# A change to a kernel

A Trainium2 kernel in raw Bass. Each change is traced through the code before it is run; then its result is given, and at the end why.

## The inputs

From the reference program:

~~~python
D_MODEL = 1024
BATCH = 1
SEQ = 256
DEPTH = 2
CTX_LEN = 256
GRID_W = 64
GLA_HEADS = 4
GLA_KEY = D_MODEL // 2
GLA_VAL = D_MODEL
GLA_DK = GLA_KEY // GLA_HEADS
GLA_DV = GLA_VAL // GLA_HEADS
GLA_GATE_RANK = 16
GLA_TAU = 16.0
GLA_CHUNK = 64
MLA_HEADS = D_MODEL // 128
MLA_Q_RANK = 3 * D_MODEL // 8
MLA_KV_RANK = D_MODEL // 4
MLA_NOPE = 128
MLA_ROPE = 64
MLA_V = 128
MLA_SCALE = (MLA_NOPE + MLA_ROPE) ** -0.5
ROPE_F = MLA_ROPE // 4
ROPE_BASE = 10000.0
Q_BLOCK = 128
CONV_CH = D_MODEL
CONV_WIDTH = 31
D_FF = 128 * ((8 * D_MODEL // 3 + 127) // 128)
FFN_CONV_WIDTH = 3
DN_ALPHA = (2.0 * DEPTH) ** 0.25
DN_BETA = (8.0 * DEPTH) ** -0.25
NORM_EPS = 1e-6
IN_SPLITS = (GLA_KEY, GLA_KEY, GLA_VAL, GLA_VAL, GLA_GATE_RANK, GLA_GATE_RANK,
             MLA_Q_RANK, MLA_KV_RANK, MLA_ROPE, 2 * CONV_CH, 3 * D_MODEL)
N_IN = sum(IN_SPLITS)
N_MIXERS = 4
HEAD_DIM = 64
N_HEADS = D_MODEL // HEAD_DIM
ROT_DIM = HEAD_DIM // 4
ROPE_THETA = 500000.0
N_HEADS_DIL = 8
def setup_inputs(seed=0):
    out = dict(first_inputs(seed))
    for name, value in second_inputs(seed + 1).items():
        if name != "x":
            out[name + "_2"] = value
    return out
def setup_inputs(seed=0):
    import zlib
    import numpy as np
    out = dict(_drawn_inputs(seed))
    spreads = {}
    factors = {'ctx': 7.696,
     'c_ctx': 4.781,
     'b_ada': 5.178,
     'b_in': 8.0,
     'gla_wa_f': 8.0,
     'gla_ba_f': 8.0,
     'gla_wa_b': 8.0,
     'gla_ba_b': 8.0,
     'gla_norm_g': 8.0,
     'mla_q_norm': 8.0,
     'mla_kv_norm': 8.0,
     'mla_wuq': 8.0,
     'mla_wukv': 3.214,
     'mla_wo': 2.933,
     'conv_db': 8.0,
     'conv_ln_g': 8.0,
     'conv_ln_b': 8.0,
     'ffn_db': 8.0,
     'g_ple_2': 7.563}
    for name, (base, spread) in spreads.items():
        noise = np.random.default_rng([zlib.crc32(name.encode()), seed]).standard_normal(out[name].shape)
        drawn = base * np.exp(spread * noise) if base else spread * noise
        out[name] = __import__('jax').numpy.asarray(drawn.astype(out[name].dtype))
    for name, factor in factors.items():
        out[name] = (out[name] * factor).astype(out[name].dtype)
    return out
~~~

## The kernel

This version passes the check below. Parts that the changes do not touch are left out, as marked.

~~~python
import math
from contextlib import ExitStack
import numpy as np
import concourse.bass as bass
from concourse import mybir
F32 = mybir.dt.float32
F32R = mybir.dt.float32r
U8 = mybir.dt.uint8
I32 = mybir.dt.int32
ALU = mybir.AluOpType
ACT = mybir.ActivationFunctionType
AX = mybir.AxisListType.X
# ... lines 13 to 36 left out
C_Q, C_K, C_V, C_R, C_GR, C_CQ, C_CKV, C_KR, C_CA, C_CG, C_BG = (
    0, 512, 1024, 2048, 3072, 3104, 3488, 3744, 3808, 4832, 5856)
def shape_constants():
    i = np.arange(P)
    cols, at = ([], []), {}
    def add(name, m, late=0):
        at[name] = (late, sum(c.shape[1] for c in cols[late]), m.shape[1])
# ... lines 44 to 67 left out
    masks = []
    for s in LEVELS:
        same = (i[:, None] // (2 * s)) == (i[None, :] // (2 * s))
        late = (i // s) % 2 == 1
        masks += [same & ~late[:, None] & late[None, :], same & late[:, None] & ~late[None, :]]
# ... lines 73 to 83 left out
    return (np.concatenate(cols[0], 1), np.concatenate(cols[1], 1),
            np.concatenate(masks, 1).astype(np.float32), at)
def vector_rows(a):
# ... lines 87 to 89 left out
    for l in range(2):
        b = a["b_in"][l]
        for name, c0, n in (("bq", C_Q, 512), ("bk", C_K, 512), ("br", C_R, 1024), ("bcq", C_CQ, 384),
# ... lines 93 to 107 left out
class Plan:
    def __init__(self):
# ... lines 110 to 115 left out
        self.units, self.unit_at, self.split_after = [], {}, {}
# ... lines 117 to 130 left out
    def tiles(self, name, n):
        self.reserve(name, n)
        for j in range(n):
            self.place(self.first[name] + j)
    def gemm(self, name, chunks, split=lambda i: False, after=lambda j: None, done=0, total=0):
        if not done:
            self.reserve(name, total or sum(ends for _, ends in chunks))
            self.chunk0[name] = len(self.chunk_at)
        t = self.first[name] + done
        for i, (loads, ends) in enumerate(chunks):
            c = len(self.loads)
            if split(i):
                for j in range(ends):
                    self.unit_at[t + j] = len(self.units)
                    self.units.append((t + j, c, j))
                self.split_after[c] = len(self.units)
            self.loads.append(loads)
            self.chunk_at.append(None)
            for j in range(ends):
                self.place(t)
                t += 1
                if j == ends - 1:
                    self.chunk_at[c] = self.signals["gemm"]
                after(j)
            if not ends:
                self.signals["gemm"] += 1
                self.chunk_at[c] = self.signals["gemm"]
# ... lines 158 to 182 left out
def build(nc, a, consts, late_consts, masks, const_at, out):
    W = a
    base = (nc.sbuf_base + 63) // 64 * 64
    limit = nc.sbuf_usable_end
    def new(name, shape, at, dt=F32):
        size = (int(np.prod(shape[1:])) * (1 if dt == U8 else 4) + 63) // 64 * 64
        assert at + size <= limit, (name, at + size - limit)
        return nc.alloc_sbuf_tensor_at(name, list(shape), dt, offset=at), at + size
# ... lines 191 to 198 left out
    for name, ap in rows:
        where[name] = r0
        n, did = ap.shape[0], 0
# ... lines 202 to 212 left out
    RAW, CN, MK, VEC, MOD, CT, SC, RSC, GR, ST, TA, td_at = area(
        at, ("wring", [P, RING, CHUNK]), ("consts", [P, consts.shape[1]]), ("level_masks", [P, masks.shape[1]], U8),
        ("vectors", [P, NG * P]), ("mod", [P, 2, 48, 2]), ("c_cols", [P, 2, KD]), ("silu_c", [P, KD, 2]), ("row_scale", [P, 4]),
        ("gate_rank", [P, 512]), ("stats", [P, 2, 4]), ("tmp_act", [P, 4, 512]))
    TD, t_at = area(td_at, ("tmp_dve", [P, 4, 512]))
# ... lines 218 to 251 left out
    MOL, MOH, _ = area(s_at, ("mla_out_lo", [P, KD, 512], F32R), ("mla_out_hi", [P, KD, 512], F32R))
    XD = nc.dram_tensor("x_kept", (P, KD * 512), F32).ap()
    def weight_slot(name, hi_at, lo_at):
        return [area(at, (f"{name}_{part}", [P, KD, P], F32R))[0][:, :, :]
                for part, at in (("hi", hi_at), ("lo", lo_at))]
    SLOTS = {0: (WH[:, 0, :, :], WL[:, 0, :, :]), 1: (WH[:, 1, :, :], WL[:, 1, :, :]),
             12: (WH1[:, 0, :, :], WL1[:, 0, :, :]), 13: (WH1[:, 1, :, :], WL1[:, 1, :, :])}
    for name, slot_no, hi_at, lo_at in (
            ("conv_gate_w0", 3, s_at + 34816, s_at + 38912), ("conv_gate_w1", 4, s_at + 43008, s_at + 47104),
            ("branch_w0", 6, base + 57344, base + 61440), ("branch_w1", 7, td_at + 4096, td_at - 8192),
            ("mix_out_w", 8, base + 49152, base + 53248), ("up_w0", 9, s_at + 24576, s_at + 28672),
            ("up_w1", 10, s_at + 32768, s_at + 36864), ("up_w2", 11, s_at + 40960, s_at + 45056)):
        SLOTS[slot_no] = weight_slot(name, hi_at, lo_at)
    OVERLAP = {0: (0, 6, 8), 1: (1, 6, 8)}
    QK, V2, C2, PTK, P2, CS, SN, _ = area(
        s_at, ("b2_qk", [P, 24, SEQ]), ("b2_v", [P, 2, 1536]), ("late_consts", [P, late_consts.shape[1]]),
        ("ple_t", [P, 2, SEQ]), ("ple_rows", [P, 2, SEQ]), ("b2_cos", [P, SEQ]), ("b2_sin", [P, SEQ]))
    HN, _ = area(s_at, ("ff_h", [P, 16, 512], F32R))
    Y, SQ2, _ = area(g_at, ("b2_y", [P, KD, SEQ]), ("b2_sq", [P, KD, SEQ]))
    PW, _ = area(b_at + KD * 1024, ("ple_add", [P, KD, SEQ]))
    B2, _ = area(b_at, ("b2_operand", [P, KD, SEQ]))
    ZS, _ = area(td_at - 8192, ("stick_z", [P, 2, 2, 384]))
    LF, _ = area(td_at, ("stick_failures", [P, 2, 2, 384]))
    XS, _ = area(t_at, ("stick_arg", [P, 2, 2, 384]))
    PD, _ = area(t_at, ("dil_probs", [P, 2, 768]))
    PDT, _ = area(g_at, ("dil_probs_t", [P, 2, 768]))
    NH, NL, _ = area(base + KD * 4096, ("narrow_hi", [P, 4, KD, P], F32R), ("narrow_lo", [P, 4, KD, P], F32R))
    AN, _ = area(base + KD * 2048, ("operand_narrow", [P, KD, 512], F32R))
    PS = nc.alloc_psum_tensor("banks", [P, BANKS, 512], F32)
    RS, RSP, EPSC = GR[:, 0:SEQ], GR[:, SEQ:512], RSC[:, 2:3]
    def hidden_lo(m):
        if m < 16:
            return LOB[:, m, :]
        return LOS[:, m - 16, :] if m < 19 else LOT[:, m - 19, :] if m < 21 else LOG[:, 0, :]
    def unit_slot(u):
        first, branch, mix_out, up, late = (pl.unit_at[pl.first[name]] for name in ("co0.0", "co0.1", "wout0", "up0", "co1.0"))
        for l, end in enumerate((first, late)):
            if key_units(l) <= u < end:
                return (0, 1, 12, 13)[(u - key_units(l)) % 4]
        if u >= late:
            v = u - late
            return 3 + v if v < 2 else 6 + v % 2 if v < 32 else 9 + v % 2
        if u < branch:
            return 3 + u - first
        if u < mix_out:
            return 6 + (u - branch) % 2
        if u < up:
            return 8 if (u - mix_out) % 2 == 0 else 6
        i = u - up
        return 9 + i if i < 3 else (i - 3) % 2
    def key_units(l):
        return pl.unit_at[pl.first[f"k{l}"] + 2 * l]
    def unit_last(u):
        t = pl.units[u][0]
        for l in range(2):
            v = pl.first[f"v{l}"]
            if v <= t < v + 8:
                return t + 1 - (t - v) % 2
        return t
    def unit_before(u):
        s = unit_slot(u)
        return max((v for v in range(u) if unit_slot(v) in OVERLAP.get(s, (s,))), default=None)
    def unit_parts(u):
        return SLOTS[unit_slot(u)]
    def conv_tile(m):
        return (m + 5) % KD
    def key_halves(l, m):
        return KH[:, m, :], KL[:, m, :]
    def query_halves(l, m):
        return KH[:, m, 0:toks(l)], KL[:, m, 0:toks(l)]
    def mix_halves(l, m):
        return (AN[:, m, SEQ:512], AN[:, m, 0:SEQ]) if l else (MXH[:, m, :], MXL[:, m, :])
    def conv_halves(l, m):
        return (COL[:, m, SEQ:512], COL[:, m, 0:SEQ]) if l else (COH[:, conv_tile(m), :], COL[:, m, :])
    def mla_halves(l, h):
        return (COH[:, h, SEQ:512], COH[:, h, 0:SEQ]) if l else (MOH[:, h, :], MOL[:, h, :])
    def out_halves(l, m):
        return (GLO[:, m, SEQ:512], GLO[:, m, 0:SEQ]) if l else (AH[:, m, :], GLO[:, m, :])
    def low_on_pool(v):
        first = pl.narrow_first["sqk"]
        return v >= first + 4 and v % 2 == 1
    def low_made(v):
        return (ev("narrow_lo_pool") if low_on_pool(v) else ev("narrow_lo"),
                sum(low_on_pool(i) == low_on_pool(v) for i in range(v + 1)))
    def cn(name, n0=0, n=None):
        late, c0, w = const_at[name]
        return (C2 if late else CN)[:, c0 + n0:c0 + (w if n is None else n0 + n)]
    def vec(name, m=0, n=1):
        return VEC[:, where[name] + m:where[name] + m + n]
    pl = Plan()
    def cols_chunk(w, c0, n=256):
        kt = w.shape[0] // P
        return [((0, kt, n), w.rearrange("(t p) n -> p t n", p=P)[:, :, c0:c0 + n])]
    def cols_phase(name, w, c0, n, split=True):
        ch = []
        for c in range(0, n, 256):
            k = min(256, n - c)
            ch.append((cols_chunk(w, c0 + c, k), k // P))
        pl.gemm(name, ch, lambda i: split)
    def value_phase(name, w, c0s, ends=2, split=True):
        pl.gemm(name, [(cols_chunk(w, c0), ends) for c0 in c0s], lambda i: split)
    def branch_phase(name, wo, win, c0, halves=range(KD)):
        for h in halves:
            pl.gemm(f"{name}.{h}", [(cols_chunk(wo if h % 2 else win, (0 if h % 2 else c0) + h // 2 * 256), 2)],
# ... lines 356 to 389 left out
    for l in range(2):
        win = W["w_in"][l]
        window[l] = [[] for _ in range(16 * len(sets[l]))]
        gap = 2 * len(sets[l])
        for m in range(KD):
            window[l][gap * m + 1 - l].append(("a", m))
            window[l][gap * m + 2 - l].insert(0, ("g", m))
        if l == 0:
            for n in range(3, 32, 6):
                window[0][n] = [("ada",), ("ada",)] + window[0][n]
                window[0][n + 3].append(("ada",))
    mixer_gemm, mixer_side = {0: (0, 1, 2), 1: (0, 1, 2, 3)}, (4, 5, 6, 7)
    def gla_tiles(l):
        pl.on("side", *mixer_side)
        for c0 in sets[l]:
            pl.tiles(f"ga{l}.{c0}.qk", 2)
            for i, (s, d) in enumerate(steps):
                pl.tiles(f"ga{l}.{c0}.{i}", 1 if s == P else 2)
            pl.tiles(f"go{l}.{c0}", 4)
            pl.tiles(f"gs{l}.{c0}", 2)
    def window_tiles(l):
        win = W["w_in"][l].rearrange("(t p) n -> p t n", p=P)
        for items in window[l]:
            for what, *of in items:
                pl.on("gemm", *mixer_gemm[l])
                if what == "ada":
                    ada_slot()
                elif what == "a":
                    m = of[0]
                    pl.gemm(f"conv{l}.{m}", [([(("pair", j), win[:, :, c + m * P:c + (m + 1) * P])
                                               for j, c in enumerate((C_CA, C_CG))], 2)])
    def mla_tiles(l):
        pl.on("side", *mixer_side)
        n_units = 16 * len(sets[l])
        def score_tiles(u):
            pl.on("side", *mixer_side[0:2])
            for j in range(2):
                pl.tiles(f"m{l}.s{u + j}", 1)
            pl.on("side", *mixer_side[2:4])
        score_tiles(0)
        for u in range(0, n_units, 2):
            for j in range(2):
                pl.tiles(f"m{l}.t{u + j}", 1)
            if u + 2 < n_units:
                score_tiles(u + 2)
            for j in range(2):
                pl.tiles(f"m{l}.v{u + j}", 1)
    for l in range(2):
# ... lines 438 to 450 stand in the diff
        pl.tiles(f"st{l}", 4)
        gla_tiles(l)
        window_tiles(l)
        pl.on("gemm", *mixer_gemm[l])
        for j in range(4):
            pl.gemm(f"r{l}.{j}", [(cols_chunk(win, C_R + 256 * j), 2)],
                    after=lambda j: None if l else ada_slot(j))
        branch_phase(f"wo{l}", W["gla_wo"][l], win, C_BG)
        cols_phase(f"cq{l}", win, C_CQ, 384, False)
        cols_phase(f"ckv{l}", win, C_CKV, 256, False)
        kr = win.rearrange("(t p) n -> p t n", p=P)[:, :, C_KR:C_KR + 64]
        pl.gemm(f"kr{l}", [([(("half", 0), kr), (("half", 1), kr)], 1)])
        pl.on("side", *mixer_side)
        pl.tiles(f"cs{l}", 2)
        pl.tiles(f"krr{l}", 1)
        pl.tiles(f"cln{l}", 2)
        pl.on("gemm", *mixer_gemm[l])
        branch_phase(f"co{l}", W["conv_wo"][l], win, C_BG + 2 * D, (0,))
        wuq = W["mla_wuq"][l].rearrange("(t p) (h c) -> p t h c", p=P, c=192)
        pl.gemm(f"uq{l}", [([(("uq", j), wuq[:, :, 2 * hp + j, 0:128]) for j in range(2)]
                            + [(("uqr", j), wuq[:, :, 2 * hp + j, 128:192]) for j in range(2)], 3)
                           for hp in range(4)])
        pl.on("side", *mixer_side)
        pl.tiles(f"qrr{l}", 4)
        mla_tiles(l)
        pl.on("gemm", *mixer_gemm[l])
        wukv = W["mla_wukv"][l].rearrange("(t p) (h c) -> p t h c", p=P, c=256)
        pl.gemm(f"ukv{l}", [([(("ukv", t), wukv[:, t, :, j * 128:(j + 1) * 128]) for t in range(2)], 8)
                            for j in range(2)])
        branch_phase(f"co{l}", W["conv_wo"][l], win, C_BG + 2 * D, range(1, KD))
        branch_phase(f"mo{l}", W["mla_wo"][l], win, C_BG + D, (0, 2, 4, 6, 1, 3, 5, 7))
        pl.on("gemm", *range(BANKS))
        cols_phase(f"wout{l}", W["w_out"][l], 0, D)
        pl.tiles(f"ln1_{l}", 2)
        ch = []
        for c in range(0, FF1, 256):
            ch += [(cols_chunk(W["ffn_wup"][l], c), 2), (cols_chunk(W["ffn_wup"][l], FF1 + c), 2)]
        if l == 0:
            pl.gemm("up0", ch, lambda i: True)
        else:
            pl.narrow_gemm("up1", [(loads, (1, 1)) for loads, _ in ch], "cols")
        view = W["ffn_wdown"][l].rearrange("(t p) n -> p t n", p=P)
        pl.narrow_gemm(f"down{l}", [([((0, 11, P), view[:, k:k + 11, m * P:(m + 1) * P])], (0, int(k > 0)))
                                    for m in range(KD) for k in (0, 11)], "cols")
        pl.tiles(f"ln2_{l}", 2)
    for l in range(2):
        pl.on("side", 7)
        pl.tiles(f"mpre{l}", 1)
        if l == 0:
            pl.on("gemm", *range(7))
            ws = W["w_in_sb_2"][0]
            pl.narrow_gemm("sqk", [(cols_chunk(ws, c), (1, 1)) for c in range(0, 2 * D, 256)], "cols")
            pl.narrow_gemm("sv", [(cols_chunk(ws, c), (0, 1)) for c in range(2 * D, 3 * D, 256)], "rows")
# ... lines 504 to 520 left out
            cols_phase("b2out0", W["w_out_sb_2"][0], 0, D, False)
        else:
            wd = W["w_in_dil_2"][0]
            pl.on("gemm", 0, 1, 2, 3)
            pl.narrow_gemm("dqk", [(cols_chunk(wd, g * 1536 + c), (1, 1)) for g in range(3)
# ... lines 526 to 531 left out
            pl.narrow_gemm("dv", [(cols_chunk(wd, g * 1536 + 1024 + c), (0, 1)) for g in range(3)
# ... lines 533 to 544 left out
            cols_phase("b2out1", W["w_out_dil_2"][0], 0, D, False)
# ... lines 546 to 549 left out
        for h in range(2):
            pl.on("gemm", 0, 1, 2, 3)
            pl.narrow_gemm(f"ffin{l}.{h}", [(cols_chunk(W["w_ff_in_2"][l], c), (1, 1))
# ... lines 553 to 563 left out
        pl.narrow_gemm(f"pg{l}", [(cols_chunk(W["w_ple_gate_2"][l], c), (1, 1)) for c in range(0, D, 256)], "cols")
    pl.tiles("xout", 4)
    pe_done = {"gemm": nc.alloc_semaphore("pe_done"), "side": nc.alloc_semaphore("side_done")}
# ... lines 567 to 569 left out
    def ev(name):
        if name not in events:
            events[name] = nc.alloc_semaphore(name)
        return events[name]
# ... lines 574 to 611 left out
    F, N = pl.first, pl.count
# ... lines 613 to 625 left out
        tiles = [("co", q) for q in range(2, 16)] + [("mo", m) for m in range(KD)]
# ... lines 627 to 637 left out
    def _(sp):
        for i, c in enumerate((a["c"][0], a["c_ctx"])):
            sp.dma_start(CT[:, i, :], c.rearrange("(t p) -> p t", p=P), allow_slow_non_contiguous=True).then_inc(ev("c_in"), 16)
        def small_loads(n):
# ... lines 642 to 646 left out
            if n == pl.chunk0["gr0"] + 1:
                sp.dma_start(TD.rearrange("p a n -> p (a n)")[:, 0:masks.shape[1]], masks).then_inc(ev("masks_in"), 16)
# ... lines 649 to 702 left out
    def _(pool):
# ... lines 704 to 708 left out
        for name, did, k, r in groups[0::2]:
            w = SRC[name].shape[1]
# ... lines 711 to 727 left out
    def _(pe):
# ... lines 729 to 733 left out
        def parts(t, n, ready, tokens=None):
            u = pl.unit_at[t]
# ... lines 736 to 750 left out
        def product3(t, l, halves, ready=None, n=None):
            u = pl.unit_at[t]
            pe.wait_ge(ev("w_lo"), u + 1)
            start_tile(t)
            wh, wl = unit_parts(u)
            out = bank(t, 0, n or toks(l))
            for k in range(KD):
                if ready:
                    ready(k)
                hi, lo = halves(l, k)
                pe.matmul(out, wh[:, k, :], hi, start=k == 0, stop=False)
                pe.matmul(out, wh[:, k, :], lo, start=False, stop=False)
                mm = pe.matmul(out, wl[:, k, :], hi, start=False, stop=k == KD - 1)
            mm.then_inc(*made(t))
        def value_rows(l):
            for c in range(4):
                t = F[f"v{l}"] + 2 * c
                u = pl.unit_at[t]
# ... lines 769 to 780 left out
        def branch_split(name, l, halves, event, chosen):
            for half in chosen:
                for j in range(2):
                    t = F[f"{name}{l}.{half}"] + j
                    if half % 2:
                        product3(t, l, halves,
                                 (lambda k: pe.wait_ge(ev(event), KD * l + k + 1)) if half == 1 and j == 0 else None)
                    else:
                        product3(t, l, mix_halves, (lambda k: pe.wait_ge(ev("mix_lo"), KD * l + k + 1))
# ... lines 790 to 797 left out
        def cols_a(name, n, skip=0):
            if F[name] not in pl.unit_at:
# ... lines 800 to 806 left out
        def first_tiles(n, ready, *names, idle=0):
# ... lines 808 to 810 left out
            for name, count in names:
                c = pl.chunk0[name]
                for i in range(count):
                    t = F[name] + i
                    if t in pl.unit_at:
                        u = pl.unit_at[t]
# ... lines 817 to 852 left out
        def rows_of(name, tokens):
            if F[name] in pl.unit_at:
# ... lines 855 to 1116 left out
                                           stop=jb == 1 and c0 > 0)
                        if c0 == 0:
                            for d in range(2):
                                mm = pe.matmul(o, SS[:, d, h, e * P:(e + 1) * P], E[:, d, h, :],
                                               start=False, stop=d == 1)
                    mm.then_inc(*made(t))
                for g in range(2):
                    t = F[f"gs{l}.{c0}"] + g
                    start_tile(t)
                    for h in range(2 * g, 2 * g + 2):
                        pe.wait_ge(*freed(F[f"go{l}.{c0}"] + h))
                        for e in range(2):
                            mm = pe.matmul(bank(t, (h % 2) * SEQ, (h % 2 + 1) * SEQ), cn("ones"),
                                           TA[:, h, e * SEQ:(e + 1) * SEQ], start=e == 0, stop=e == 1)
                    mm.then_inc(*made(t))
        def mla(l):
            n_units = 16 * len(sets[l])
            def scores(u):
                c0, qt = sets[l][u // 16], mla_unit(u)[1]
                nk = 512 - c0
                i = slice(c0 + qt * P, c0 + qt * P + P)
                for j in range(2):
                    t, h = F[f"m{l}.s{u + j}"], mla_unit(u + j)[0]
                    start_tile(t)
                    pe.matmul(bank(t, 0, nk), QN[:, h, i], KN[:, h, c0:512], start=True, stop=False)
                for j in range(2):
                    t, h = F[f"m{l}.s{u + j}"], mla_unit(u + j)[0]
                    r = slice(64 * j, 64 * j + 64)
                    mm = pe.matmul(bank(t, 0, nk), QR[h // 2][r, i], KR[r, c0:512], start=False, stop=True)
                mm.then_inc(made(t)[0], 2)
            scores(0)
            for u in range(0, n_units, 2):
                c0 = sets[l][u // 16]
                nk = 512 - c0
                for j in range(2):
                    counter("probs", 1)(0)
                    turn(F[f"m{l}.t{u + j}"], [PB[:, j, i * P:(i + 1) * P] for i in range(nk // P)])
                if u + 2 < n_units:
                    scores(u + 2)
                yield
                for j in range(2):
                    t, h = F[f"m{l}.v{u + j}"], mla_unit(u + j)[0]
                    pe.wait_ge(*freed(F[f"m{l}.t{u + j}"]))
                    start_tile(t)
                    for i in range(nk // P):
                        mm = pe.matmul(bank(t, 0, P), VM[:, c0 // P + i, h * P:(h + 1) * P],
                                       PT[:, j, i * P:(i + 1) * P], start=i == 0, stop=i == nk // P - 1)
                    mm.then_inc(*made(t))
# ... lines 1165 to 1170 stand in the diff
                t = F[f"z{l}"] + m
                start_tile(t)
# ... lines 1173 to 1179 stand in the diff
            value_rows(l)
            start_tile(F[f"kt{l}"])
            keep_clock(F[f"kt{l}"], 4)
            pe.wait_ge(ev("state_keys"), 2 * (l + 1))
            for d in range(2):
                for tok in range(2):
                    turn(F[f"kt{l}"] + 2 * d + tok, [E[:, d, h, tok * P:(tok + 1) * P] for h in range(4)])
            for i in range(8):
                pe.wait_ge(*freed(F[f"v{l}"] + i))
            for i in range(4):
                pe.wait_ge(*freed(F[f"kt{l}"] + i))
            for d in range(2):
                for hp in range(2):
                    t = F[f"st{l}"] + 2 * d + hp
                    start_tile(t)
                    for j in range(2):
                        for tok in range(2):
                            h = 2 * hp + j
                            mm = pe.matmul(bank(t, j * DV, (j + 1) * DV), KT[:, d, tok, h * P:(h + 1) * P],
                                           V[:, 2 + tok, h * DV:(h + 1) * DV], start=tok == 0, stop=tok == 1)
                    mm.then_inc(*made(t))
            for i in range(4):
                pe.wait_ge(*freed(F[f"k{l}"] + i))
                pe.wait_ge(*freed(F[f"q{l}"] + i))
            for n_step, _ in enumerate(gla(l)):
                for what, *of in window[l][n_step]:
                    if what == "ada":
                        ada_slot()
                    else:
                        m, half = of[0], what == "g"
                        t = F[f"conv{l}.{m}"] + half
                        arrived(pl.chunk0[f"conv{l}.{m}"])
                        start_tile(t)
                        w = part(pl.chunk0[f"conv{l}.{m}"], ("pair", half))
                        for k in range(KD):
                            mm = pe.matmul(bank(t, 0, n), w[:, k, :], AF[:, k, 0:n], start=k == 0, stop=k == KD - 1)
                        mm.then_inc(*made(t))
            for j in range(4):
                c, t = pl.chunk0[f"r{l}.{j}"], F[f"r{l}.{j}"]
                arrived(c)
                w = part(c, (0, KD, 256))
                for j in range(2):
                    start_tile(t + j)
                    for k in range(KD):
                        mm = pe.matmul(bank(t + j, 0, n), w[:, k, j * P:(j + 1) * P], AF[:, k, 0:n],
                                       start=k == 0, stop=k == KD - 1)
                    mm.then_inc(*made(t + j))
                    if l == 0:
# ... lines 1228 to 1297 left out
            for m in range(KD):
                product3(F[f"wout{l}"] + m, l, out_halves,
# ... lines 1300 to 1447 left out
    def _(act):
# ... lines 1449 to 1451 left out
        def own(dst, src, f, **kw):
            n_own[0] += 1
            act.activation(dst, src, f, **kw).then_inc(ev("act_chain"), 1)
            act.wait_ge(ev("act_chain"), n_own[0])
# ... lines 1456 to 1473 left out
        def product(t):
            if t in pl.unit_at:
                u = pl.unit_at[t]
# ... lines 1477 to 1505 left out
        def ahead(t):
            u, v = pl.unit_at[t], n_split[0]
# ... lines 1508 to 1576 left out
        for name, did, k, r in groups[1::2]:
            w = SRC[name].shape[1]
# ... lines 1579 to 1622 left out
        def gla(l):
            n_steps = 16 * len(sets[l])
            def rectangles(l, c0, i):
                s, d = STEPS[i]
                for b in range(2):
# ... lines 1628 to 1632 left out
                    for g in range(0, P, 2 * s):
                        queries, keys = (slice(g + h.start, g + h.stop) for h in halves(d, s))
                        ins = act.activation(AT[keys, b, :, b * P + queries.start:b * P + queries.stop],
                                             src[keys, :, queries], ACT.Copy)
# ... lines 1637 to 1645 left out
                c0, i = sets[l][n_step // 16], n_step % 16
                ga = F[f"ga{l}.{c0}.qk"]
                if n_step + 3 < n_steps:
                    decay(n_step + 3)
                if i == 0:
                    for b in range(2):
                        act.wait_ge(*done(ga + b))
                        op(AT[:, b, :, b * P:(b + 1) * P], bank(ga + b).rearrange("p (h i) -> p h i", h=4), ACT.Copy,
                           free(ga + b), scale=2.0)
                    if n_step:
                        deviation(l, sets[l][0])
                if 1 <= i <= 2:
                    t = F[f"ga{l}.{c0}.{i - 1}"]
                    act.wait_ge(*done(t))
                    op(AT[:, 0, :, P:2 * P] if i == 1 else AT[:, 1, :, 0:P],
                       bank(t).rearrange("p (h i) -> p h i", h=4), ACT.Copy, free(t))
                if 3 <= i <= 6:
                    rectangles(l, c0, i - 1)
                if i == 15 and c0 == 0:
                    for d, cum in enumerate((CF, CB)):
                        act.wait_ge(*done(pl.last(f"ga{l}.{c0}.{12 + d}")))
                        op(E[:, d, :, :], cum[:, :, 0:SEQ], ACT.Exp, (ev("end_exp"), 1), scale=1.0 / TAU)
                yield
                if i < 15:
                    continue
                for h in range(4):
                    t = F[f"go{l}.{c0}"] + h
                    act.wait_ge(*done(t))
                    if h == 0:
                        act.wait_ge(*freed(F[f"z{l}"] + 7))
                        if l == 0 and c0 == 0:
                            act.wait_ge(ev("gla_normed"), 2)
                    act.activation(B[:, 2 * h:2 * h + 2, c0:c0 + SEQ], bank(t).rearrange("p (e i) -> p e i", e=2),
                                   ACT.Copy)
                    op(TA[:, h, :], bank(t), ACT.Square, free(t))
        act.wait_ge(ev("mod_zeroed"), 1)
        for b in range(4):
            ada_rows(0, b)
        for l in range(2):
            n = toks(l)
            if l == 0:
                act.wait_ge(*done(pl.last("vec")))
            else:
                act.wait_ge(*done(pl.last("down0")))
            for m in range(KD):
                act.wait_ge(ev("operand_a"), KD * 2 * l + m + 1)
                op(KH[:, m, :], AF[:, m, :], ACT.Copy, (ev("keys_hi"), 1))
            split(n_split[0])
            split(n_split[0])
            log_table()
            for m in range(8):
                if m == 4 or m == 6:
                    split(n_split[0])
                t = F[f"z{l}"] + m
                act.wait_ge(*done(t))
                if m >= 2:
                    act.wait_ge(*freed(t - 2))
                ta = TA[:, m % 2, :]
                own(ta, bank(t), ACT.Abs, bias=vec(f"baf{l}" if m < 4 else f"bab{l}", m % 4))
                own(ta, ta, ACT.Exp, scale=-1.0)
                op(ta, ta, ACT.Ln, (ev("softplus"), 1), bias=1.0)
            while n_split[0] <= pl.unit_at[pl.last(f"v{l}")]:
                split(n_split[0])
            for d in range(2):
                act.wait_ge(ev("state_diff"), st_n[0] + 1)
                st_n[0] += 1
                op(E[:, d, :, :], E[:, d, :, :], ACT.Exp, (ev("state_exp"), 1), scale=1.0 / TAU)
            for i in range(4):
                t = F[f"kt{l}"] + i
                act.wait_ge(*done(t))
                op(KT[:, i // 2, i % 2, :], bank(t), ACT.Copy, free(t))
            act.wait_ge(*freed(pl.last(f"v{l}")))
            for i in range(4):
                t = F[f"st{l}"] + i
                act.wait_ge(*done(t))
                op(SS[:, i // 2, 2 * (i % 2):2 * (i % 2) + 2, :], bank(t).rearrange("p (h e) -> p h e", h=2),
                   ACT.Copy, free(t))
            for n_step, _ in enumerate(gla(l)):
                for what, *of in due(l, n_step):
                    gla_item(l, what, of)
            for what, *of in due_late(l):
                gla_item(l, what, of)
            deviation(l, 0)
            for m in range(KD):
                t = F[f"r{l}.{m // 2}"] + m % 2
                act.wait_ge(*done(t))
                if m == 0:
                    act.wait_ge(ev("gla_normed"), 2 * (3 if l else 2))
                if m >= 2:
                    act.wait_ge(*freed(F[f"r{l}.{m // 2 - 1}"] + m % 2))
                act.activation(TA[:, m % 2, 0:n], bank(t, 0, n), ACT.Sigmoid,
                               bias=vec(f"br{l}", m)).then_inc(ev("r_sig"), 1)
                if l == 0:
                    ada_slot(m % 2)
            wo = gates(f"wo{l}", l, 0, n)
            for q in range(2 * KD):
                if q % 4 < 2:
                    next(wo)
                if l == 0:
                    if q == 0:
                        act.wait_ge(ev("x_saved"), 16)
                    if q % 2:
# ... lines 1748 to 1859 left out
            up, up1 = pl.unit_at.get(F[f"up{l}"]), pl.narrow_first["up1"]
# ... lines 1861 to 2090 left out
    def _(dve):
        n_own = [0]
        def own(ins):
            n_own[0] += 1
            ins.then_inc(ev("dve_chain"), 1)
            dve.wait_ge(ev("dve_chain"), n_own[0])
# ... lines 2097 to 2155 left out
        def lows(u):
            while n_low[0] <= min(u, len(pl.units) - 1):
                v = n_low[0]
                n_low[0] += 1
                hi, lo = unit_parts(v)
                dve.wait_ge(ev("w_hi"), v + 1)
                tt(lo, unit(v)[1], hi.bitcast(F32), ALU.subtract).then_inc(ev("w_lo"), 1)
# ... lines 2163 to 2212 left out
            then(KD - 1)
        def rotate(t, x, cos, sin, event, k):
            dve.wait_ge(*done(t))
            tt(TD[:, k, 0:SEQ], bank(t, 0, SEQ), sin, ALU.mult).then_inc(*free(t))
            own(tt(x, x, cos, ALU.mult))
            dve.wait_ge(*freed(t))
            tt(x, x, TD[:, k, 0:SEQ], ALU.add).then_inc(ev(event), 1)
        def run(gen):
            for _ in gen:
                pass
        merged, n_root, n_dev = [0], [0], [0]
        for i in range(2):
            dve.wait_ge(ev("sigmoid_c"), i + 1)
            tt(SC[:, :, i], CT[:, i, :], TA[:, i, 0:KD], ALU.mult).then_inc(ev("silu_c"), 1)
        for i in range(KD):
            t = F["xin"] + i
            dve.wait_ge(*done(t))
            dve.tensor_copy(X[:, i, :], bank(t)).then_inc(*free(t))
        for i in range(N["vec"]):
            t = F["vec"] + i
            w = min(4, NG - 4 * i) * P
            dve.wait_ge(*done(t))
            dve.tensor_copy(VEC[:, i * 512:i * 512 + w], bank(t, 0, w)).then_inc(*free(t))
        for i in range(N["vec"]):
            dve.wait_ge(*freed(F["vec"] + i))
        def ada_mod(l, b):
            t = F[f"adat{l}.{b}"]
            dst = MOD[:, l, 4 * b:4 * b + 4, :]
            dve.wait_ge(*done(t))
            tt(dst, bank(t, 0, P).rearrange("p (m s) -> p m s", s=32)[:, :, 0:2],
               vec(f"ada{l}", 4 * b, 4).unsqueeze(2).broadcast_to([P, 4, 2]), ALU.add).then_inc(*free(t))
            dve.wait_ge(*freed(t))
            if b in (2, 3, 8, 9):
                own(ts(dst, dst, 1.0, None, ALU.add))
        ada_seen = [0]
        def ada_slot(spare=False):
            k = ada_seen[0]
            if not ada_due(k, spare):
                return
            ada_seen[0] += 1
            if k % 3 == 2:
                ada_mod(*ada_late[k // 3])
        for b in range(4):
            ada_mod(0, b)
        e_n, st_n, p_n = [0], [0], [0]
        for l in range(2):
            n = toks(l)
# ... lines 2260 to 2268 stand in the diff
            dve.wait_ge(*done(t))
            ts(GR[0:32, :], bank(t)[0:32, :], VEC[0:32, where[f"bgr{l}"]:where[f"bgr{l}"] + 1], None,
               ALU.add).then_inc(*free(t))
            def keys(m0, m1):
                for m in range(m0, m1):
                    t = F[f"k{l}"] + m
                    dve.wait_ge(*done(t))
# ... lines 2276 to 2283 stand in the diff
                dve.wait_ge(*done(t))
                dve.wait_ge(ev("softplus"), 8 * l + m + 1)
                own(ts(TD[:, 0, :], bank(t), b, 0.0, ALU.add, ALU.min))
                cum = (CF if m < 4 else CB)[:, m % 4, :]
                for s in range(2):
                    i = slice(s * SEQ, (s + 1) * SEQ)
                    ins = dve.tensor_tensor_scan(cum[:, i], TD[:, 0, i], TA[:, m % 2, i], 0.0, ALU.add, ALU.subtract)
                    if s == 1 and m < 4:
                        ins.then_inc(*free(t))
                    else:
                        own(ins)
                if m < 4:
                    dve.wait_ge(*freed(t))
                else:
                    own(tt(TD[:, 0, :], TD[:, 0, :], TA[:, m % 2, :], ALU.subtract))
                    own(dve.tensor_copy(TD[:, 1, 0:2], cum.rearrange("p (s n) -> p s n", n=SEQ)[:, :, SEQ - 1]))
                    own(tt(cum, TD[:, 0, :], cum, ALU.subtract))
                    own(ts(cum[:, 0:SEQ], cum[:, 0:SEQ], TD[:, 1, 0:1], None, ALU.add))
                    ts(cum[:, SEQ:512], cum[:, SEQ:512], TD[:, 1, 1:2], None, ALU.add).then_inc(*free(t))
                    dve.wait_ge(*freed(t))
# ... lines 2304 to 2310 stand in the diff
                ts(Q[:, m, 0:n], bank(t, 0, n), vec(f"bq{l}", m), DK ** -0.5, ALU.add, ALU.mult).then_inc(*free(t))
                lows(pl.unit_at[t] + 4)
            dve.wait_ge(ev("v_bias_in"), 16 * (l + 1))
            for i in range(8):
                t = F[f"v{l}"] + i
                c, tok = slice(i // 2 * 256, i // 2 * 256 + 256), slice(2 * (i % 2), 2 * (i % 2) + 2)
                dve.wait_ge(*done(t))
                tt(V[:, tok, c], bank(t).rearrange("p (k n) -> p k n", k=2),
                   BV[:, c].unsqueeze(1).broadcast_to([P, 2, 256]), ALU.add).then_inc(*free(t))
                if i % 2:
                    lows(min(pl.unit_at[t] + 4, pl.unit_at[pl.last(f"v{l}")]))
            for d, (cum, at_) in enumerate(((CF, 511), (CB, SEQ))):
                tt(E[:, d, :, :], cum[:, :, at_:at_ + 1].broadcast_to([P, 4, SEQ]), cum[:, :, SEQ:512],
                   ALU.subtract).then_inc(ev("state_diff"), 1)
            for d in range(2):
                st_n[0] += 1
                dve.wait_ge(ev("state_exp"), st_n[0])
                tt(E[:, d, :, :], E[:, d, :, :], K[:, :, SEQ:512], ALU.mult).then_inc(ev("state_keys"), 1)
            ns = len(segs(l))
            if l:
                dve.wait_ge(*done(pl.last("up0")))
            dve.memset(HP[:, :, 0:ns, 0:HALF], 0.0)
            dve.memset(HP[:, :, 0:ns, HALF + SEQ:], 0.0).then_inc(ev("conv_padded"), 1)
            def taps():
                for m in range(KD):
                    dst = CV[:, m, 0:n].rearrange("p (s n) -> p s n", n=SEQ)
                    for k in range(TAPS):
                        src = HP[:, m % HPS, 0:ns, k:k + SEQ]
                        w = vec(f"cdw{l}", k * KD + m)
                        if k == 0:
                            dve.wait_ge(*freed(F[f"conv{l}.{m}"]))
                            own(ts(dst, src, w, vec(f"cdb{l}", m), ALU.mult, ALU.add))
                        elif k < TAPS - 1:
                            own(stt(dst, src, w, dst, ALU.mult, ALU.add))
                        else:
                            stt(dst, src, w, dst, ALU.mult, ALU.add).then_inc(ev("conv_out"), 1)
                        yield
            todo, ready = taps(), [0]
            def fill(k):
                k = min(k, ready[0])
                ready[0] -= k
                for _ in range(k):
                    next(todo)
            def conv_in(m):
                t = F[f"conv{l}.{m}"]
                x = HP[:, m % HPS, 0:ns, HALF:HALF + SEQ]
                dve.wait_ge(*freed(t + 1))
                stt(x, bank(t, 0, n).rearrange("p (s n) -> p s n", n=SEQ), vec(f"bca{l}", m), x, ALU.add,
# ... lines 2359 to 2361 left out
            def diff(n_step):
# ... lines 2363 to 2369 left out
                queries, keys = halves(d, s)
                e = e_parts(n_step, s)
                tt(e[:, :, :, queries], cum[:, :, :, queries], mid, ALU.subtract)
                tt(e[:, :, :, keys], mid, cum[:, :, :, keys], ALU.subtract).then_inc(ev("level_diff"), 1)
# ... lines 2374 to 2381 left out
            def pick(c0, i):
# ... lines 2383 to 2385 left out
                for b in range(2):
# ... lines 2387 to 2390 left out
                    mask = MK[:, mi * P:(mi + 1) * P]
# ... lines 2392 to 2475 left out
            lows(n_low[0] + 1)
# ... lines 2477 to 2496 left out
            for m in range(KD):
# ... lines 2498 to 2500 left out
                if m == 5:
                    lows(n_low[0] + 1)
# ... lines 2503 to 2538 left out
            for u in range(0, n_units, 2):
                if u + 2 < n_units:
                    softmax(u + 2)
                for left, (name, q) in zip(range(len(fillers[u // 2]), 0, -1), fillers[u // 2]):
                    filler(name, q)
                    if left > 2:
                        lows(n_low[0])
                value(u)
                value(u + 1)
                lows(n_low[0] + min(len(fillers[u // 2]), 2) - 1)
# ... lines 2549 to 2559 left out
            for q in range(KD):
                next(mo)
                lows(n_low[0])
# ... lines 2563 to 2570 left out
            def up_weights(m):
                if l and m >= 5:
                    narrow(up1 + m - 5, 0)
                if 0 < m < KD - 1 or l == 0 and m:
                    lows(n_low[0] + m // 7)
            residual(f"wout{l}", n, SQB, up_weights)
            def trunk_low(m):
                low(l, m)
                if m == KD - 2:
                    if l:
                        narrow(up1 + 3, 0)
                    else:
                        lows(n_low[0])
# ... lines 2584 to 2628 left out
            else:
                down, up_last = pl.narrow_first["down0"], pl.unit_at[pl.last("up0")]
                for m in range(0, FT1, 2):
                    u = pl.unit_at[F["up0"] + 2 * m]
                    ffn_taps(m, 0)
                    lows(min(u + (2 if m else 3), up_last))
# ... lines 2635 to 2637 left out
                    lows(min(u + 3, up_last))
# ... lines 2639 to 2641 left out
                    lows(min(u + 4, up_last))
# ... lines 2643 to 2646 left out
                    lows(min(u + 5, up_last))
# ... lines 2648 to 2862 left out
def kernel(**inputs):
# ... lines 2864 to 2868 left out
    early, late, masks, const_at = shape_constants()
    arrays, aps = {}, {}
    for name in [*_INS, "early_consts", "late_consts", "level_masks"]:
        v = {"early_consts": early, "late_consts": late, "level_masks": masks}.get(name)
        v = _np.ascontiguousarray(inputs[name] if v is None else v)
        arrays[f"in_{name}_dram"] = v
        aps[name] = nc.dram_tensor(f"in_{name}_dram", v.shape, _mybir.dt.from_np(v.dtype), kind="ExternalInput").ap()
# ... lines 2876 to 2879 left out
~~~

## The check

Each version is built for the chip and then run in the instruction-level simulator with its race detector on. The run must end, and the outputs must be finite and agree with the reference within bounds. A version can fail by a data race, a semaphore race, a deadlock, NaN or inf, wrong values, a read of memory that it has not written, or a refusal by the build. The simulator fills memory that was never written with NaN and refuses most reads of bytes that still belong to an earlier tile.

## Change 1, to the kernel above

~~~diff
--- before.py
+++ after.py
@@ -438,13 +438,9 @@
         win = W["w_in"][l]
         pl.on("gemm", *range(BANKS))
         cols_phase(f"gr{l}", win, C_GR, P, False)
-        if l == 0:
-            pl.tiles(f"z{l}", 8)
-            cols_phase(f"k{l}", win, C_K, 512)
-        else:
-            pl.gemm(f"k{l}", [(cols_chunk(win, C_K), 2)], total=4)
-            pl.tiles(f"z{l}", 8)
-            pl.gemm(f"k{l}", [(cols_chunk(win, C_K + 256), 2)], lambda i: True, done=2)
+        pl.gemm(f"k{l}", [(cols_chunk(win, C_K), 2)], lambda i: l == 0, total=4)
+        pl.tiles(f"z{l}", 8)
+        pl.gemm(f"k{l}", [(cols_chunk(win, C_K + 256), 2)], lambda i: True, done=2)
         cols_phase(f"q{l}", win, C_Q, 512)
         value_phase(f"v{l}", win, range(C_V, C_V + D, 256), 2)
         pl.tiles(f"kt{l}", 4)
@@ -1165,6 +1161,9 @@
         for l in range(2):
             n = toks(l)
             first_tiles(512, a_ready(), (f"gr{l}", 1), *([(f"k{l}", 2)] if l else []), idle=5 * l)
+            if l == 0:
+                for m in range(2):
+                    product3(F["k0"] + m, 0, key_halves, None if m else lambda k: pe.wait_ge(ev("keys_lo"), k + 1), 512)
             pe.wait_ge(*freed(F[f"gr{l}"]))
             pe.wait_ge(ev("gate_w_in"), 32 * (l + 1))
             for m in range(8):
@@ -1173,7 +1172,7 @@
                 pe.matmul(bank(t), WA[0:32, m * P:(m + 1) * P], GR[0:32, :],
                           start=True, stop=True).then_inc(*made(t))
             pe.wait_ge(ev("keys_lo"), KD * (l + 1))
-            for m in range(2 * l, 4):
+            for m in range(2, 4):
                 product3(F[f"k{l}"] + m, l, key_halves, n=512)
             for m in range(4):
                 product3(F[f"q{l}"] + m, l, query_halves)
@@ -2260,9 +2259,9 @@
             assert l == 0 or ada_seen[0] == 3 * len(ada_late)
             if l == 0:
                 operand_a()
-                dve.wait_ge(ev("masks_in"), 16)
-                own(dve.tensor_copy(MK[:, :], TD.rearrange("p a n -> p (a n)")[:, 0:masks.shape[1]]))
             for m in range(KD):
+                if l == 0 and m in (2, 5):
+                    lows(m // 5)
                 dve.wait_ge(ev("keys_hi"), KD * l + m + 1)
                 tt(KL[:, m, :], AF[:, m, :], KH[:, m, :].bitcast(F32), ALU.subtract).then_inc(ev("keys_lo"), 1)
             t = F[f"gr{l}"]
@@ -2276,8 +2275,11 @@
                     ts(K[:, m, :], bank(t), vec(f"bk{l}", m), None, ALU.add).then_inc(*free(t))
                     if t in pl.unit_at:
                         lows(pl.unit_at[t] + 4)
+            if l == 0:
+                dve.wait_ge(ev("masks_in"), 16)
+                own(dve.tensor_copy(MK[:, :], TD.rearrange("p a n -> p (a n)")[:, 0:masks.shape[1]]))
             lows(key_units(l) + 1)
-            keys(0, 2 * l)
+            keys(0, 2)
             for m in range(8):
                 t = F[f"z{l}"] + m
                 b = vec(f"baf{l}" if m < 4 else f"bab{l}", m % 4)
@@ -2304,7 +2306,7 @@
                 if m == 4 or m == 6:
                     lows(n_low[0])
             dve.wait_ge(*freed(F[f"z{l}"] + 7))
-            keys(2 * l, 4)
+            keys(2, 4)
             for m in range(4):
                 t = F[f"q{l}"] + m
                 dve.wait_ge(*done(t))
~~~

### Trace

1. The hunks, in order.
 a. Plan: for l=0 the order becomes `gr0`, `k0` tiles 0-1, `z0` (8 tiles), `k0` tiles 2-3. The first chunk is split when `l == 0`. Layer 1 keeps its form. Touches PSUM bank order, the `gemm` counts and the unit list.
 b. PE: for l=0, two `product3` calls on `k0` tiles 0 and 1 come before the gate work, gated by `w_lo` and `keys_lo`.
 c. PE: the later key loop becomes `range(2, 4)` for both layers.
 d. DVE: the mask copy TD to MK leaves its place after `operand_a()`; `lows(0)` and `lows(1)` enter the KL loop at m=2 and m=5.
 e. DVE: the mask copy now follows the definition of `keys`; `keys(0, 2 * l)` becomes `keys(0, 2)`.
 f. DVE: `keys(2 * l, 4)` becomes `keys(2, 4)`.

2. Plan. `split(i)` is called inside `gemm`, so the lambda sees the current l. For l=0 the first call reserves 4 tiles, sets `chunk0` and makes units 0 and 1. `pl.tiles` adds no loads. The second call has `done=2`, skips the reservation, starts at t = first+2 and makes units 2 and 3. Chunk and unit numbers match the former ones, and `key_units(0)` stays 0. For l=1 the lambda is False, `unit_at` has no entry for tiles 0-1, and the former plan results. This closes.

3. Banks. With all 8 banks in turn and `gr0` on bank b, `k0.0` and `k0.1` take b+1 and b+2, z0 to z4 take b+3 to b+7, z5 takes b, z6 takes b+1 and z7 takes b+2. PE issues gr, k0.0, k0.1, z0..z7, k0.2, k0.3, which is the plan's order. z6 then needs `k0.0` freed, and DVE frees it in `keys(0, 2)`, before its z loop. The order itself closes.

4. Can PE reach the end of `k0.0` and `k0.1`? `product3` waits `w_lo` >= 1, then `keys_lo` >= k+1, and for the second tile `w_lo` >= 2. On ACT, the eight `keys_hi` copies wait only on `operand_a`, which DVE has finished before the KL loop. Then ACT runs `split(n_split[0])` twice, for units 0 and 1, in slots 0 and 1, which no earlier unit used. On DVE, KL 0 and 1 are made, `lows(0)` waits `w_hi` >= 1, KL 2 to 4 follow, `lows(1)` waits `w_hi` >= 2, then KL 5 to 7. m//5 gives 0 at m=2 and 1 at m=5, the intended units. No ACT wait printed here depends on the later KL parts. The two tiles complete, and `keys_lo` reaches 8.

5. The mask copy. The DMA fills TD at chunk `gr0`+1. Between the old and the new place DVE writes KL, low halves and GR. The first printed write of TD after that is `TD[:, 0, :]` in the z loop, which comes after the moved copy. The copy still waits `masks_in` >= 16, and `own` waits for its completion. MK is first read in `pick`, much later. This closes.

6. The early low halves write through `unit_parts(0)` and `unit_parts(1)`, that is WL slots. The lines that place WL are left out, so an alias with an earlier buffer cannot be excluded from the address sums. DVE has by then waited for xin, vec and the first four ada blocks, and the hunk gives the slots no new address. No fault is shown here.

7. `keys(0, 2)` for l=0. The body is:
 `ts(K[:, m, :], bank(t), ...).then_inc(*free(t))`, then `if t in pl.unit_at: lows(pl.unit_at[t] + 4)`.
 For l=1, tiles 0 and 1 are not in `unit_at`, so the early call never ran `lows`. For l=0 both tiles are units now. At m=0 the call is `lows(0 + 4)`. After `lows(key_units(0) + 1)` `n_low` is 2, so the loop has v = 2, 3, 4 to make, and the first trip is `dve.wait_ge(ev("w_hi"), 3)`.
 Question: does ACT produce the third high half without anything from DVE's z loop?

8. ACT after its two splits: `log_table()`, then the z loop. The printed split calls in it are `if m == 4 or m == 6: split(n_split[0])`. The body of `split` is left out. That one call makes one unit follows from the pairing in code that passes: two calls against `lows(key_units(l) + 1)` (two units), and one call each at m=4 and m=6 against one `lows(n_low[0])` each. The loop `while n_split[0] <= ...: split(n_split[0])` fits that too. `w_hi` is thus 2 on entry to the z loop, and unit 2 is due at m=4.

9. ACT's way to m=4. m=0 and m=1 wait for `done(z0)` and `done(z1)`, and PE provides them: it finishes `k0.1`, needs GR freed by DVE (done before `keys`) and issues z0 onward. At m=2 ACT meets `if m >= 2: act.wait_ge(*freed(t - 2))`, that is freed(z0). The only free of z0 printed is DVE's second scan, `if s == 1 and m < 4: ins.then_inc(*free(t))`, inside DVE's z loop at m=0. That loop stands after `keys(0, 2)` in DVE's program.

10. The cycle: DVE waits in `lows(4)`, v=2, for `w_hi` >= 3. ACT makes that at its z step m=4, beyond a wait at m=2 for z0 to be freed. DVE frees z0 only after it returns from `keys(0, 2)`. Each engine runs its own instruction stream in order, as the Trainium skill's architecture overview describes, so neither can go round its wait. PE cannot help: it writes neither semaphore, and it stalls at z6 or z7 or at the `k0.2` product for lack of `w_lo` 3.
 Could `log_table` hide a split? It is left out, but even one extra unit would leave v=3 and v=4 owing, and unit 4 reuses slot 0.

11. The former order avoided this: `keys(0, 4)` for l=0 came after the whole z loop, when ACT had passed m=6 and entered its `while` of splits, which does not wait on z frees. `keys(2, 4)` now stands there and is harmless. Layer 1 is unaffected.

12. Weighing. The plan, the bank order, the mask move and the early low halves show no fault in the printed lines. The `lows(unit + 4)` inside `keys`, now run for l=0 before the z loop, closes a wait cycle between DVE and ACT on every schedule, before any output is written. The forecast is a deadlock in layer 0, with DVE on `w_hi` and ACT on the free of z0.

Verdict before the run: it deadlocks (chance of passing: 4 in 100).

### Result

The version deadlocked.

~~~text
DeadlockException: Deadlock detected!
simulate(): machine quiescent with 17 timeline(s) still parked — deadlock:
  Core 0: ACT waits for DVE, DVE waits for ACT.
  Core 0: ACT is stuck at I-18534 (Activation, kernel.py:1453): bank_free6 (Sem108) is 2 and must be >= 3. DVE I-23155 (TensorScalarPtr, kernel.py:2292) would add 1, but comes 8 instructions after I-23140, where DVE is stuck; 144 more instruct
~~~

## Trying a fix

Steps 7 to 10 found it. DVE, at I-23140, is the wait on `w_hi` in `lows(4)` under `keys(0, 2)`; ACT, at I-18534, is the `Abs` of z2, held on `bank_free6` 2 for 3; line 2292 is the z0 scan that would free the bank. The printed message is cut after "144 more instruct".

~~~diff
--- before.py
+++ after.py
@@ -2274,5 +2274,5 @@
                     dve.wait_ge(*done(t))
                     ts(K[:, m, :], bank(t), vec(f"bk{l}", m), None, ALU.add).then_inc(*free(t))
-                    if t in pl.unit_at:
+                    if m >= 2:
                         lows(pl.unit_at[t] + 4)
             if l == 0:
~~~

The early `keys(0, 2)` now only frees its two banks, so DVE enters the z loop. There `lows(n_low[0])` makes units 2 and 3 at m=4 and m=6, which `k0.2` and `k0.3` need; `keys(2, 4)` then reaches `lows(6)` and `lows(7)` as before, with ACT in its `while`. Layer 1 is unchanged. The remaining risk is a race over the early low halves or the later mask copy, where placements are left out; it looks small. Chance of passing: 85 in 100.

The patched version passed the check.

The pass confirms that nothing in the early key tiles needs more than units 0 and 1; it was not run on a chip. It cures the fault and adds no order; only the look-ahead from tiles 0 and 1 is given up. `keys(0, 2)` does not "only" free banks: `ts(K[:, m, :], ...)` also writes K. The message names no `w_hi`; that reading rests on steps 7 and 8. The moved mask copy and early low halves passed together, not alone.

## Why change 1 failed

The rule comes from the code and the message: an in-order stream must not wait for an increment that another stream issues only after a wait on something the first stream gives later.

Before the change, layer 0's `keys(0, 4)` followed the whole z loop, so its look-ahead calls met an ACT that had no more frees of z tiles to wait for. Layer 1's early tiles 0 and 1 were not units, so the guard kept `lows` from running there.

A chip would hang too: these are real semaphore waits, and the Trainium skill's page on debugging hangs lists an unsatisfiable set of semaphore waits as a cause.

The trace in hindsight. Steps 7 to 10 decided the case, and they hold.

Step 8 rested on `split`, whose body is left out, and step 10 on `log_table`; the deadlock shows that neither breaks the cycle. The doubt about WL in step 6 was not settled by the failure. The patched version keeps the same early low halves and passed, so the check found no fault in them. No second fault showed.

To carry over. When work is moved ahead of a loop that two engines share, follow the look-ahead calls inside the moved body: a guard such as `if t in pl.unit_at` can be true in the new place, and the call behind it can wait for something the other engine makes only inside that loop.
